# A change to a kernel

A Trainium2 kernel in Tile. Each change is traced through the code before it is run; then its result is given, and at the end why.

## The inputs

From the reference program:

~~~python
D_MODEL = 1024
BATCH = 1
SEQ = 256
DEPTH = 2
GRID_W = 64
HEAD_DIM = 64
NA_HEADS = (D_MODEL // 2) // HEAD_DIM
GQA_Q_HEADS = (D_MODEL // 2) // HEAD_DIM
GQA_KV_HEADS = GQA_Q_HEADS // 4
NA_KH_MAX = 8
NA_KW = 16
ROPE_THETA = 10000.0
Q_BLOCK = 128
NA_WIDTH = NA_HEADS * HEAD_DIM
GQA_WIDTH = GQA_Q_HEADS * HEAD_DIM
KV_WIDTH = GQA_KV_HEADS * HEAD_DIM
MIX_WIDTH = NA_WIDTH + GQA_WIDTH
IN_SPLITS = [NA_WIDTH, NA_WIDTH, NA_WIDTH, GQA_WIDTH, KV_WIDTH, KV_WIDTH]
IN_WIDTH = sum(IN_SPLITS)
IN_SPLIT_POINTS = [int(p) for p in np.cumsum(IN_SPLITS)[:-1]]
MEM_LEN = 256
MEM_HEADS = 4
MEM_HEAD_DIM = 128
MEM_WIDTH = MEM_HEADS * MEM_HEAD_DIM
D_FF = ((8 * D_MODEL // 3 + 127) // 128) * 128
CONV_W = 3
EPS = 1e-6
NEG_INF = -1e30
SSD_HEADS = 16
SSD_HEAD_DIM = 64
SSD_WIDTH = SSD_HEADS * SSD_HEAD_DIM
SSD_GROUPS = 4
SSD_STATE = 128
CONV_K = 4
SSD_CHUNK = 128
CONV_DIM = SSD_WIDTH + 2 * SSD_GROUPS * SSD_STATE
ATT_HEADS = 16
ATT_HEAD_DIM = 64
BAND_BLOCK = 128
def setup_inputs(seed=0):
    out = dict(first_inputs(seed))
    for name, value in second_inputs(seed + 1).items():
        if name != "x":
            out[name + "_2"] = value
    return out
def setup_inputs(seed=0):
    import zlib
    import numpy as np
    out = dict(_drawn_inputs(seed))
    spreads = {}
    factors = {'norm_mix': 4.271,
     'gqa_q_norm': 8.0,
     'gqa_k_norm': 8.0,
     'norm_mem_q': 8.0,
     'norm_mem_kv': 7.56,
     'ffn1_norm_2': 4.058,
     'd_skip_2': 37.256,
     'ssd_norm_2': 12.816,
     'q_norm_2': 22.08,
     'k_norm_2': 77.141,
     'ffn2_norm_2': 5.913,
     'conv_b_2': 3.253,
     'dt_bias_2': 2.711,
     'a_log_2': 3.3}
    for name, (base, spread) in spreads.items():
        noise = np.random.default_rng([zlib.crc32(name.encode()), seed]).standard_normal(out[name].shape)
        drawn = base * np.exp(spread * noise) if base else spread * noise
        out[name] = __import__('jax').numpy.asarray(drawn.astype(out[name].dtype))
    for name, factor in factors.items():
        out[name] = (out[name] * factor).astype(out[name].dtype)
    return out
~~~

## The kernel

This version passes the check below. Parts that the changes do not touch are left out, as marked.

~~~python
from contextlib import ExitStack
import numpy as np
import concourse.bass as bass
import concourse.tile as tile
from concourse import mybir
from concourse._compat import with_exitstack
F32 = mybir.dt.float32
F32R = mybir.dt.float32r
I32 = mybir.dt.int32
AF = mybir.ActivationFunctionType
ALU = mybir.AluOpType
AX = mybir.AxisListType
P = 128
S = 256
D = 1024
L = 2
KD = D // P
DFF = 2816
NF = DFF // P
EPS = 1e-6
NEG = -1e30
MAGIC = float(0x5EF74000)
PF = {}
# ... lines 24 to 33 left out
NPF = _n
RB = {}
# ... lines 36 to 41 left out
NRB = _n
CO = {}
# ... lines 44 to 50 left out
NCO = _n
def constants():
    c = np.zeros((P, NCO), np.float32)
    def put(name, a):
        o, w = CO[name]
        c[:, o : o + w] = np.asarray(a, np.float32).reshape(P, w)
# ... lines 57 to 80 left out
    put("naneg", np.tile(np.where(ok, 0.0, NEG), (2, 1)))
    return c
def expand_rpb(rpb):
    rr, c = np.divmod(np.arange(P), 64)
    j = np.arange(6)
    c2 = np.arange(64)
    off = c2[None, :] - c[:, None]
    inside = np.abs(off) <= 15
    col = np.clip(off, -15, 15) + 15
    row = j[None, :] + 5 - rr[:, None]
    g = rpb[:, :, row[:, :, None], col[:, None, :]]
    g = np.where(inside[None, None, :, None, :], g, rpb.dtype.type(0))
    return np.ascontiguousarray(g.transpose(0, 2, 1, 3, 4)).reshape(L, P, 8 * 6 * 64)
def unit(a, spec):
    kind, name, l, r0, c0 = spec
    if kind == "G":
        (ng, nv), (cg, cv) = name, c0
        both = np.stack([a[ng][l][:, cg : cg + P], a[nv][l][:, cv : cv + P]], 1)
        return both.reshape(KD, P, 2 * P).transpose(1, 0, 2).reshape(P, 2048)
    w = a[name][l]
    if kind == "T":
        z = np.zeros((P, 2048), w.dtype)
        z.reshape(P, 2, KD, P)[:, 0, :, :16] = w[:, c0 : c0 + 16].reshape(KD, P, 16).transpose(1, 0, 2)
        return z
    if kind == "W":
        return w[:, c0 : c0 + 256].reshape(8, P, 256).transpose(1, 0, 2).reshape(P, 2048)
    if kind == "M":
        if name == "w_out" and r0 == 512:
            w, r0 = w[512:].reshape(2, 4, 64, -1).transpose(1, 0, 2, 3).reshape(512, -1), 0
        return w[r0 : r0 + 512, c0 : c0 + 512].reshape(4, P, 512).transpose(1, 0, 2).reshape(P, 2048)
    return w[r0 : r0 + 256, :].reshape(2, P, 1024).transpose(1, 0, 2).reshape(P, 2048)
N_UNITS = 306
LOW = 512
LOOK2, RATE2, RATE3 = 2, 1.0, 1.4
ZC, XC, DTC, QC, KC, VC = 0, 1024, 3072, 3088, 4112, 5136
class Ring:
    N = {"w1": (14, 256), "w2": (7, 640), "rb": (2, 256)}
    def __init__(self, pool):
        self.pool = pool
    def tile(self, shape, dt, tag, name, bufs=None):
        n, size = self.N[tag]
        t = self.pool.tile([P, size], dt, tag=tag, name=name, bufs=n)
        k = int(np.prod(shape[1:]))
        t = t[:, :k]
        if len(shape) == 3:
            t = t.rearrange("p (a b) -> p a b", a=shape[1])
        return t
def run(g):
    for _ in g:
        pass
def weave(main, fill, rate, owed=0.0):
    for _ in main:
        owed += rate
        while owed >= 1:
            next(fill, None)
            owed -= 1
def chain(*gens):
    for g in gens:
        yield from g
@with_exitstack
def two_blocks(ctx: ExitStack, tc: tile.TileContext, specs, x, mem, wall, pf, rowb, fin, rpb, cst, out):
    nc = tc.nc
    V, A, G, T = nc.vector, nc.scalar, nc.gpsimd, nc.tensor
    keep = ctx.enter_context(tc.tile_pool(name="keep", bufs=1))
    wp = ctx.enter_context(tc.tile_pool(name="wp", bufs=4))
    big = ctx.enter_context(tc.tile_pool(name="big", bufs=1))
    wk = Ring(ctx.enter_context(tc.tile_pool(name="wk", bufs=1)))
    sm = ctx.enter_context(tc.tile_pool(name="sm", bufs=2))
    psp = ctx.enter_context(tc.tile_pool(name="psp", bufs=8, space=bass.MemoryType.PSUM))
    def ps(name):
        return psp.tile([P, 512], F32, tag="ps", name=name)
    C = keep.tile([P, NCO], F32, name="C")
    PFt = keep.tile([P, L, NPF], F32, name="PFt")
    RBt = keep.tile([P, L, NRB], F32, name="RBt")
    X = big.tile([P, 2, D], F32, tag="x", name="x_in")
    pfs = pf.rearrange("p (l n) -> p l n", l=L)
    def load_x(q, c, n):
        for tt in range(2):
            q.dma_start(X[:, tt, c : c + n], x[0, tt * P : (tt + 1) * P, c : c + n])
    def load_first():
        nc.scalar.dma_start(C[:, :P], cst[:, :P])
        load_x(nc.sync, 0, 256)
        nc.scalar.dma_start(PFt[:, 0, :8], pfs[:, 0, :8])
        load_x(nc.scalar, 256, 256)
        warm = wk.tile([P, 512], F32, tag="w2", name="warm")
        G.memset(warm, 0.0)
        p = ps("warm")
        for _ in range(3):
            T.matmul(p[:, :S], warm[:, :P], warm[:, :S], start=True, stop=True)
    def load_rest():
        nc.sync.dma_start(PFt[:, 0, 8:], pfs[:, 0, 8:])
        nc.sync.dma_start(C[:, P:], cst[:, P:])
        nc.sync.dma_start(RBt, rowb.rearrange("(o l) n -> o l n", o=1).to_broadcast([P, L, NRB]))
        nc.sync.dma_start(PFt[:, 1, :], pfs[:, 1, :])
    def cc(name):
        o, w = CO[name]
        return C[:, o : o + w]
    ident, ones, gt, le = cc("ident"), cc("ones"), cc("gt"), cc("le")
    def pfc(name, l, i=0, n=1):
        o, _ = PF[name]
        return PFt[:, l, o + i : o + i + n]
    def rbc(name, l):
        o, w = RB[name]
        return RBt[:, l, o : o + w]
    gtr = None
    qm = keep.tile([P, 8, S], F32, name="qm")
    rows = [slice(0, 64), slice(64, 128)]
    ahead = {}
    last_load = [None]
    def wunit(kind, name, l, a, b):
        key = (kind, name, l, a, b)
        if key in ahead:
            return ahead.pop(key)
        u = len(specs)
        specs.append((kind, name, l, a, b))
        hi = wp.tile([P, 2048], F32R, tag="hi", name=f"hi{u}", bufs=3)
        lo = wp.tile([P, 2048], F32R, tag="lo", name=f"lo{u}", bufs=3)
        for c in range(1 if kind == "T" else 2):
            s = slice(c * 1024, (c + 1) * 1024)
            raw = wp.tile([P, 1024], F32, tag="raw", name=f"raw{u}_{c}", bufs=4)
            n = 512 if u == 0 else 1024
            for i in range(0, 1024, n):
                q = slice(c * 1024 + i, c * 1024 + i + n)
                last_load[0] = nc.sync.dma_start(raw[:, i : i + n], wall[u, :, q])
                A.activation(hi[:, q], raw[:, i : i + n], AF.Copy)
            for i in range(0, 1024, LOW):
                q = slice(c * 1024 + i, c * 1024 + i + LOW)
                V.tensor_tensor(lo[:, q], raw[:, i : i + LOW], hi[:, q].bitcast(F32), ALU.subtract)
        return hi, lo
    def mm3(o, st, mv, first, last):
        for i, (a, b) in enumerate(((0, 0), (0, 1), (1, 0))):
            T.matmul(o, st[a], mv[b], start=first and i == 0, stop=last and i == 2)
    def cut(pair, lo, hi):
        return [t[:, lo:hi] for t in pair]
    class Features:
        def __init__(self, nm, tag):
            self.t = [[None] * 2 for _ in range(2)]
            self.nm, self.tag = nm, tag
        def half(self, h):
            if self.t[h][0] is None:
                self.t[h] = [big.tile([P, 4, S], F32R, tag=f"{self.tag}{h}{z}", name=f"{self.tag}{h}{z}_{self.nm}") for z in range(2)]
            return self.t[h]
        def k(self, k, tt=None):
            s = slice(None) if tt is None else slice(tt * P, (tt + 1) * P)
            return [t[:, k % 4, s] for t in self.half(k // 4)]
        def four(self, h, tt):
            return [t[:, :, tt * P : (tt + 1) * P] for t in self.half(h)]
    def wcut(wt, k, j):
        return cut(wt, k * 256 + j * P, k * 256 + (j + 1) * P)
    def gen_W(wt, outs, hT):
        for j in range(2):
            for k in range(KD):
                mm3(outs[j], wcut(wt, k, j), hT.k(k), k == 0, k == KD - 1)
                if k % 2:
                    yield
    def gen_W4(wts, outs, hT):
        for k in range(KD):
            for u in range(2):
                for j in range(2):
                    mm3(outs[2 * u + j], wcut(wts[u], k, j), hT.k(k), k == 0, k == KD - 1)
                yield
    def gen_M(name, l, a, b, outs, xT, k0=0, nk=KD):
        for k in range(nk):
            if k % 4 == 0:
                wt = wunit("M", name, l, a + k * P, b)
            for tt, o in outs:
                mm3(o, xT.k(k0 + k, tt), cut(wt, (k % 4) * 512, (k % 4 + 1) * 512), k == 0, k == nk - 1)
                yield
    def steps(g, n):
        for _ in range(n):
            next(g)
    def rsqrt2(h, n, nm):
        yi = sm.tile([P, 32], I32, tag="nwi", name=f"yi_{nm}")
        y = sm.tile([P, 32], F32, tag="nwy", name=f"y_{nm}", bufs=4)
        t = sm.tile([P, 32], F32, tag="nwt", name=f"t_{nm}")
        V.tensor_scalar(yi[:, :n], h.bitcast(I32), 1, None, ALU.logical_shift_right)
        V.tensor_scalar(y[:, :n].bitcast(I32), yi[:, :n], -1.0, MAGIC, ALU.mult, ALU.add)
        for i in range(3):
            V.tensor_tensor(t[:, :n], y[:, :n], y[:, :n], ALU.mult)
            V.tensor_tensor(t[:, :n], t[:, :n], h, ALU.mult)
            V.scalar_tensor_tensor(y[:, :n], t[:, :n], 1.5, y[:, :n], ALU.subtract, ALU.mult, reverse0=True)
        return y[:, :n]
    def row_r(src, nm):
        ss = sm.tile([P, 2, 2], F32, tag="ss", name=f"ss_{nm}")
        for c in range(2):
            for tt in range(2):
                junk = wk.tile([P, 512], F32, tag="w2", name=f"junk_{nm}{tt}{c}")
                A.activation(junk, src[:, tt, c * 512 : (c + 1) * 512], AF.Square, accum_out=ss[:, c, tt : tt + 1])
        h = sm.tile([P, 32], F32, tag="hh", name=f"h_{nm}")
        V.tensor_tensor(h[:, 0:2], ss[:, 0, :], ss[:, 1, :], ALU.add)
        V.tensor_scalar(h[:, 0:2], h[:, 0:2], 0.5 / D, 0.5 * EPS, ALU.mult, ALU.add)
        return rsqrt2(h[:, 0:2], 2, nm)
    def bcast_r(r, nm, rb):
        dg = wk.tile([P, 2, P], F32, tag="w1", name=f"dg_{nm}")
        for tt in range(2):
            V.tensor_scalar(dg[:, tt, :], ident, r[:, tt : tt + 1], None, ALU.mult)
        p = ps(f"rb_ps_{nm}")
        T.matmul(p[:, :S], ones, dg.rearrange("p a b -> p (a b)"), start=True, stop=True)
        A.copy(rb, p[:, :S])
    class Norm:
        def __init__(self, src, gain, nm, tag="hT"):
            self.src, self.gain, self.nm = src, gain, nm
            self.hT = Features(nm, tag)
            self.started = False
        def start(self):
            if not self.started:
                self.tr(0)
        def tr(self, half):
            self.started = True
            hi, lo = self.hT.half(half)
            for kp in range(2 * half, 2 * half + 2):
                p = ps(f"tr_{self.nm}{kp}")
                for j in range(2):
                    k = 2 * kp + j
                    for tt in range(2):
                        T.transpose(p[:, j * S + tt * P : j * S + (tt + 1) * P], self.src[:, tt, k * P : (k + 1) * P], ident)
                for j in range(2):
                    k = 2 * kp + j
                    g = self.gain(k)
                    A.activation(hi[:, k % 4, :], p[:, j * S : (j + 1) * S], AF.Copy, scale=g)
                    V.scalar_tensor_tensor(lo[:, k % 4, :], p[:, j * S : (j + 1) * S], g, hi[:, k % 4, :].bitcast(F32), ALU.mult, ALU.subtract)
        def stats(self):
            self.r = row_r(self.src, self.nm)
        def bc(self):
            self.rb = wk.tile([P, S], F32, tag="rb", name=f"rb_{self.nm}")
            bcast_r(self.r, self.nm, self.rb)
    def b2(ap, n=2):
        return ap.rearrange("p (o m) -> p o m", o=1).to_broadcast([ap.shape[0], n, ap.shape[1]])
    def bl(ap, m):
        return ap.rearrange("p (n o) -> p n o", o=1).to_broadcast([ap.shape[0], ap.shape[1], m])
    def order(later, earlier):
        tc.add_manual_dep(
            later.ins, earlier.ins.name, mybir.DependencyInfo(mybir.DependencyClass.NoSync, mybir.DependencyReason.DATA),
            reason="order")
    def two(ap):
        return ap.rearrange("p (a b) -> p a b", a=2)
    def split(dst, src):
        A.copy(dst[0], src)
        V.tensor_tensor(dst[1], src, dst[0].bitcast(F32), ALU.subtract)
    def residual(tt, c, p, scale=None):
        s = slice(c * 512, (c + 1) * 512)
        if scale is None:
            V.tensor_tensor(X[:, tt, s], p, X[:, tt, s], ALU.add)
        else:
            V.scalar_tensor_tensor(X[:, tt, s], p, scale, X[:, tt, s], ALU.mult, ALU.add)
    class Pair:
        def __init__(self, hs, at, st, nm, n, kts, scores, soft, v, vcol, w):
            self.__dict__.update(hs=hs, at=at, st=st, nm=nm, n=n, kts=kts, scores=scores, soft=soft, v=v, vcol=vcol, w=w, end=None, mate=None, beside=None)
        def S(self):
            n = self.n
            if self.mate is None:
                p = ps(f"s_{self.nm}")
                at = [p[:, b * n : (b + 1) * n] for b in range(2)]
                for b in range(2):
                    self.scores(at[b], b)
                self.pr = [self.soft(at[b], b) for b in range(2)]
                self.divide()
            elif self.mate is not True:
                both = (self, self.mate)
                p = [ps(f"s{b}_{self.nm}") for b in range(2)]
                for j, x in enumerate(both):
                    for b in range(2):
                        x.scores(p[b][:, j * n : (j + 1) * n], b)
                for j, x in enumerate(both):
                    x.pr = [x.soft(p[b][:, j * n : (j + 1) * n], b) for b in range(2)]
                    x.divide()
        def divide(self):
            rd = sm.tile([P, 2], F32, tag="rd", name=f"rd_{self.nm}", bufs=4)
            V.reciprocal(rd, self.den)
            for b in range(2):
                V.tensor_scalar(self.pr[b][:, : self.n], self.pr[b][:, : self.n], rd[:, b : b + 1], None, ALU.mult)
        def T(self):
            p = ps(f"pt_{self.nm}")
            n = self.n
            for b in range(2):
                for kt in range(self.kts):
                    T.transpose(p[:, b * n + kt * P : b * n + (kt + 1) * P], self.pr[b][:, kt * P : (kt + 1) * P], ident)
            self.pt = wk.tile([P, 512], F32, tag="w2", name=f"pts_{self.nm}")
            A.copy(self.pt[:, : 2 * n], p[:, : 2 * n])
        def V(self):
            st, w, n = self.st, self.w, self.n
            if "po" not in st:
                st["po"] = ps(f"po_{self.nm}")
            both = [(b, kt) for b in range(2) for kt in range(self.kts)]
            if w == 64:
                both.sort(key=lambda x: x[1])
            for b, kt in both:
                r, c = (rows[b], self.at) if w == 64 else (slice(0, P), self.at + b)
                T.matmul(st["po"][r, c * P : (c + 1) * P], self.v[:, kt, self.vcol(b) : self.vcol(b) + w],
                         self.pt[:, b * n + kt * P : b * n + (kt + 1) * P], start=kt == 0, stop=kt == self.kts - 1)
    def attention(nm, nheads, tts, mixT, base, group, keys, scores, soft, v, vcol, apart=1, fours=True):
        w = 512 // group
        pairs = []
        for tt in tts:
            for g0 in range(0, nheads, group):
                st = {}
                firsts = [i for i in range(group) if (i // apart) % 2 == 0]
                for n_, a in enumerate(firsts):
                    hs = (g0 + a, g0 + a + apart)
                    den = sm.tile([P, 2], F32, tag="den", name=f"den_{nm}{tt}{g0}{a}", bufs=4)
                    pairs.append(Pair(
                        hs, n_ if w == 64 else a, st, f"{nm}{tt}_{g0 + a}", keys(tt), keys(tt) // P,
                        lambda o, b, hs=hs, tt=tt: scores(o, hs[b], tt),
                        lambda s, b, hs=hs, tt=tt, den=den: soft(s, hs[b], tt, den[:, b : b + 1], f"{nm}{tt}_{hs[b]}"),
                        v, lambda b, hs=hs: vcol(hs[b]), w))
                    pairs[-1].den = den
                    if fours and n_ % 2:
                        pairs[-2].mate, pairs[-1].mate = pairs[-1], True
                def put(st=st, tt=tt, g0=g0):
                    split(mixT.four(base + g0 * w // 512, tt), st["po"].rearrange("p (a b) -> p a b", a=4))
# ... lines 391 to 393 left out
    def pipeline(pairs, look=1, before_v=None, drain=5, lag=2):
        pend = []
        n = len(pairs)
        for i in range(-look, n + 1):
# ... lines 398 to 407 left out
            if i >= 1:
                pairs[i - 1].V()
                if pairs[i - 1].end:
                    pairs[i - 1].end[0]()
                    pend.append((i + lag, lambda k=pairs[i - 1].end[1]: done.add(k)))
                yield
            while pend and pend[0][0] <= i:
# ... lines 415 to 421 left out
    def after(key, g):
        while key not in done:
            yield
        yield from g
    last_exp = [None]
    def softmax(s, bias, den, nm):
        n = s.shape[1]
        mx = sm.tile([P, 1], F32, tag="nmx", name=f"nmx_{nm}", bufs=6)
        pr = wk.tile([P, 256], F32, tag="w1", name=f"pr_{nm}")
        if bias is None:
            V.tensor_reduce(mx, s, AX.X, ALU.max, negate=True)
            A.activation(pr[:, :n], s, AF.Exp, bias=mx, accum_out=den)
        else:
            sb = wk.tile([P, 256], F32, tag="w1", name=f"sb_{nm}")
            V.tensor_tensor_reduce(out=sb[:, :n], in0=s, in1=bias, scale=-1.0, scalar=3e38, op0=ALU.add, op1=ALU.min, accum_out=mx)
            last_exp[0] = A.activation(pr[:, :n], sb[:, :n], AF.Exp, bias=mx, scale=-1.0, accum_out=den)
        return pr
    def mixer1(l, nrm, nx):
        TCS = big.tile([P, 2, 2, 2, 64], F32, tag="tab", name=f"tab{l}")
        for ci, tn in enumerate(("cos", "sin")):
            src = cc(tn).rearrange("p (t n) -> p t n", t=2)
            for qk, (which, sc) in enumerate((("gqa_q_norm", 0.125), ("gqa_k_norm", 1.0))):
                gain = rbc(which, l)
                gs = sm.tile([P, 64], F32, tag="gs", name=f"gs{tn}{qk}{l}")
                if tn == "cos":
                    V.tensor_scalar(gs, gain, sc, 1.0, ALU.mult, ALU.mult)
                else:
                    g4 = gain.rearrange("p (a b c) -> p a b c", a=2, b=2)
                    s4 = gs.rearrange("p (a b c) -> p a b c", a=2, b=2)
                    for hf in range(2):
                        V.tensor_scalar(s4[:, :, hf, :], g4[:, :, 1 - hf, :], sc, 1.0, ALU.mult, ALU.mult)
                V.tensor_tensor(TCS[:, ci, qk], src, b2(gs), ALU.mult)
        A8 = big.tile([P, 2, D], F32, tag="b8a", name=f"A8{l}")
        G8 = big.tile([P, 2, D], F32, tag="b8b", name=f"G8{l}")
# ... lines 456 to 458 left out
        p = [ps(f"gq{l}{tt}") for tt in range(2)]
        g = gen_M("w_in", l, 0, 1536, list(enumerate(p)), nrm.hT)
        nrm.start()
        steps(g, 4)
# ... lines 463 to 466 left out
        for tt in range(2):
            A.activation(gr[:, tt, 0:512], p[tt], AF.Copy, scale=r[:, tt : tt + 1])
        wt = wunit("W", "w_in", l, 0, 2048)
        p = ps(f"gkv{l}")
        for tt in range(2):
            for k in range(KD):
                mm3(p[:, tt * S : (tt + 1) * S], nrm.hT.k(k, tt), cut(wt, k * 256, (k + 1) * 256), k == 0, k == KD - 1)
        for tt in range(2):
            A.activation(gr[:, tt, 512:768], p[:, tt * S : (tt + 1) * S], AF.Copy, scale=r[:, tt : tt + 1])
        nrm.bc()
        rb = nrm.rb
        ssq = sm.tile([P, 2, 10], F32, tag="ssq", name=f"ssq{l}")
        for tt in range(2):
            sq = wk.tile([P, 640], F32, tag="w2", name=f"sq{l}{tt}")
            A.activation(sq, gr[:, tt, 0:640], AF.Square)
            V.tensor_reduce(ssq[:, tt, :], sq.rearrange("p (h d) -> p h d", d=64), AX.X, ALU.add)
        h_ = sm.tile([P, 32], F32, tag="hh", name=f"h_g{l}")
# ... lines 484 to 486 left out
        for tt in range(2):
            qn = wk.tile([P, 640], F32, tag="w2", name=f"qn{l}{tt}")
            V.tensor_tensor(qn.rearrange("p (h d) -> p h d", d=64), gr[:, tt, 0:640].rearrange("p (h d) -> p h d", d=64),
                            bl(f[:, tt * 10 : (tt + 1) * 10], 64), ALU.mult)
            t1 = wk.tile([P, 640], F32, tag="w2", name=f"t1{l}{tt}")
            t2 = wk.tile([P, 640], F32, tag="w2", name=f"t2{l}{tt}")
            def v5(ap, nh):
                return ap.rearrange("p (h a b c) -> p h a b c", h=nh, b=2, c=16)
# ... lines 495 to 508 left out
        for u in range(2):
            p = ps(f"naq{l}{u}")
            run(gen_W(wunit("W", "w_in", l, 0, u * 256), [p[:, 0:S], p[:, S:]], nrm.hT))
            V.scalar_tensor_tensor(qm[:, 2 * u : 2 * u + 2, :], two(p), 0.125, b2(rb), ALU.mult, ALU.mult)
        def turn_gqa():
            pk = ps(f"gkt{l}")
            for tt in range(2):
                t1 = roped[tt]
                pq = ps(f"gqt{l}{tt}")
                for i in range(4):
                    T.transpose(pq[:, i * P : (i + 1) * P], t1[:, i * P : (i + 1) * P], ident)
                T.transpose(pk[:, tt * P : (tt + 1) * P], t1[:, 512:640], ident)
                A.copy(qm[:, 4:8, tt * P : (tt + 1) * P], pq.rearrange("p (a b) -> p a b", a=4))
            A.copy(gkT, pk[:, :S])
        for u in range(2):
            p = ps(f"nak{l}{u}")
            g = gen_W(wunit("W", "w_in", l, 0, 512 + u * 256), [p[:, 0:S], p[:, S:]], nrm.hT)
            if u == 1:
                steps(g, 5)
# ... lines 528 to 530 left out
        for kg in range(2):
            ahead["M", "w_in", l, kg * 512, 1024] = wunit("M", "w_in", l, kg * 512, 1024)
        TB = big.tile([P, 8, 384], F32, tag="b12", name=f"TB{l}")
        order(nc.sync.dma_start(TB, rpb[l].rearrange("p (h n) -> p h n", h=8)), last_load[0])
        def mask_bias(h):
            t = TB[:, h, :].rearrange("p (j c) -> p j c", c=64)
            V.tensor_tensor(t, t, b2(cc("naneg"), 6), ALU.add)
        def values():
            p = [ps(f"nav{l}{tt}") for tt in range(2)]
            yield from gen_M("w_in", l, 0, 1024, list(enumerate(p)), nrm.hT)
            for tt in range(2):
                A.activation(nv[:, tt, :], p[tt], AF.Copy, scale=r[:, tt : tt + 1])
            done.add(f"nv{l}")
        mixT = Features(f"a{l}", "mix")
        def gqa_scores(o, h, tt):
            e = rows[h // 4]
            T.matmul(o, qm[e, 4 + h % 4, tt * P : (tt + 1) * P], gkT[e], start=True, stop=True)
        def na_scores(o, h, tt):
            e = rows[h % 2]
            T.matmul(o, qm[e, h // 2, tt * P : (tt + 1) * P], nkT[e, h // 2, :], start=True, stop=True)
        def na_bias(h, tt):
            return TB[:, h, (2 - 2 * tt) * 64 : (2 - 2 * tt) * 64 + S]
        full = lambda tt: S
        gqa = attention(f"gq{l}", 8, (0, 1), mixT, 1, 8, full, gqa_scores,
                        lambda s, h, tt, den, nm: softmax(s, None, den, nm), gr, lambda h: 640 + (h // 4) * 64, apart=4)
        for h, x in enumerate(gqa):
            x.beside = lambda h=h: mask_bias(h)
        na = attention(f"na{l}", 8, (0, 1), mixT, 0, 8, full, na_scores,
                       lambda s, h, tt, den, nm: softmax(s, na_bias(h, tt), den, nm), nv, lambda h: h * 64)
        units_g = []
        def half_g(tt):
            for c in range(2):
                p = ps(f"wg{l}{c}{tt}")
                if tt == 0:
                    units_g.append(wunit("M", "w_out", l, 512, c * 512))
                for k in range(4):
                    mm3(p, mixT.k(4 + k, tt), cut(units_g[c], k * 512, (k + 1) * 512), k == 0, k == 3)
                    yield
                residual(tt, c, p)
        units = []
        def half_n(tt, c):
            p = ps(f"wn{l}{c}{tt}")
            if tt == 0:
                units.append(wunit("M", "w_out", l, 0, c * 512))
            for k in range(4):
                mm3(p, mixT.k(k, tt), cut(units[c], k * 512, (k + 1) * 512), k == 0, k == 3)
                if k % 2:
                    yield
            residual(tt, c, p)
# ... lines 580 to 589 left out
    r_mem = keep.tile([P, 2], F32, name="r_mem")
    rb_mem = keep.tile([P, S], F32, name="rb_mem")
    def memory1(l, nrm, nx):
        A8 = big.tile([P, 2, D], F32, tag="b8a", name=f"Am{l}")
        M8 = big.tile([P, 2, D], F32, tag="b8c", name=f"M8{l}")
# ... lines 595 to 597 left out
        MEM = big.tile([P, 2, D], F32, tag="b12", name=f"MEM_{l}")
        nc.sync.dma_start(MEM, mem[0].rearrange("(t p) d -> p t d", p=P))
        mn = Norm(MEM, lambda k: pfc("norm_mem_kv", l, k), f"mem{l}", "mix")
        p = [ps(f"mq{l}{j}") for j in range(4)]
        g = gen_W4([wunit("W", "w_mem_q", l, 0, u * 256) for u in range(2)], [a[:, :S] for a in p], nrm.hT)
        nrm.start()
        steps(g, 4)
# ... lines 605 to 617 left out
        for u in range(2):
            p = ps(f"mk{l}{u}")
            run(gen_W(wunit("W", "w_mem_kv", l, 0, u * 256), [p[:, 0:S], p[:, S:]], mn.hT))
            if l == 0 and u == 0:
                bcast_r(r_mem, "mem", rb_mem)
            V.tensor_tensor(mkT[:, 2 * u : 2 * u + 2, :], two(p), b2(rb_mem), ALU.mult)
        def values():
            p = [ps(f"mv{l}{tt}") for tt in range(2)]
            yield from gen_M("w_mem_kv", l, 0, 512, list(enumerate(p)), mn.hT)
            for tt in range(2):
                A.activation(mv[:, tt, :], p[tt], AF.Copy, scale=r_mem[:, tt : tt + 1])
        def scores(o, h, tt):
            T.matmul(o, mq[:, h, tt * P : (tt + 1) * P], mkT[:, h, :], start=True, stop=True)
        vals = values()
        steps(vals, 4)
        mixT = Features(f"m{l}", "mix")
        pairs = attention(f"me{l}", 4, (0, 1), mixT, 0, 4, lambda tt: S, scores,
                          lambda s, h, tt, den, nm: softmax(s, None, den, nm), mv, lambda h: h * P, fours=False)
        units = []
        def half(tt, c):
            p = ps(f"mo{l}{c}{tt}")
            if tt == 0:
                units.append(wunit("M", "w_mem_o", l, 0, c * 512))
            for k in range(4):
                mm3(p, mixT.k(k, tt), cut(units[c], k * 512, (k + 1) * 512), k == 0, k == 3)
                if k % 2:
                    yield
            residual(tt, c, p)
        def ready():
            run(vals)
# ... lines 648 to 655 left out
        run(g)
    def ffn(nrm, nx, names, cols, down_name, l, nm, act, scale, bc_at=2):
        aT = Features(f"f{nm}", "mix")
        acc = []
# ... lines 660 to 666 left out
        def next_unit():
            wt = wunit(*seq.pop(0))
            if seq:
                ahead[seq[0]] = wunit(*seq[0])
            return wt
        def up(f):
            p = ps(f"up{nm}_{f}")
            run(gen_W(next_unit(), [p[:, 0:S], p[:, S:]], hT))
            return f, two(p)
        def up_first():
            p = [ps(f"up{nm}_{f}{z}")[:, :S] for f in range(2) for z in range(2)]
            g = gen_W4([next_unit() for f in range(2)], p, hT)
            nrm.start()
            steps(g, 4)
            nrm.tr(1)
            nrm.stats()
            run(g)
            return [(0, p[0:2]), (1, p[2:4])]
        def finish(f, p):
            split(aT.k(f % 8), act(f, p))
        def down(g):
# ... lines 688 to 690 left out
            for c in range(2):
                for tt in range(2):
# ... lines 693 to 697 left out
                    if g == NF // 2 - 1:
                        residual(tt, c, acc[tt][c], scale)
        held = up_first()
        if bc_at == 2:
# ... lines 702 to 714 left out
    def conv_ffn(l, nrm, nx):
        def act(f, p):
            rb = nrm.rb
            u = wk.tile([P, 2, 259], F32, tag="w2", name=f"ub{l}_{f}")
# ... lines 719 to 726 left out
            for z in range(2):
                ft = f + z * NF
                wc = [pfc("conv_w", l, j * 44 + ft) for j in range(3)]
                t = wk.tile([P, S], F32, tag="w1", name=f"cv{z}_{l}_{f}")
                A.activation(t, u[:, z, 1:257], AF.Identity, bias=pfc("conv_b", l, ft), scale=wc[1])
                V.scalar_tensor_tensor(t, u[:, z, 0:256], wc[0], t, ALU.mult, ALU.add)
                V.scalar_tensor_tensor(t, u[:, z, 2:258], wc[2], t, ALU.mult, ALU.add)
# ... lines 734 to 738 left out
    def swiglu(l, nrm, nx, which, bc_at=2):
        nm = f"{which}{l}"
        def act(f, p):
            rb = nrm.rb
            u = wk.tile([P, 2, S], F32, tag="w2", name=f"u2_{nm}_{f}")
# ... lines 744 to 748 left out
            sg = wk.tile([P, S], F32, tag="w1", name=f"sg_{nm}_{f}")
            A.activation(sg, u[:, 0, :], AF.Silu)
            a = wk.tile([P, S], F32, tag="w1", name=f"a_{nm}_{f}")
# ... lines 752 to 754 left out
    def mixer2(l, nrm, nx):
        nm = f"b{l}"
        kT = big.tile([P, 8, S], F32, tag="b8c", name=f"kT_{nm}")
        vv = big.tile([P, 2, D], F32, tag="b8b", name=f"v_{nm}")
        qg = sm.tile([P, 1], F32, tag="qg", name=f"qg_{nm}")
        V.tensor_scalar(qg, pfc("q_norm_2", l), 0.125, None, ALU.mult)
        def normed(z, c, p):
            ssq = sm.tile([P, 16], F32, tag="ssq2", name=f"ssq_{nm}{z}{c}")
            for tt in range(2):
                sq = wk.tile([P, 512], F32, tag="w2", name=f"sq_{nm}{z}{c}{tt}")
                A.activation(sq, p[tt], AF.Square, scale=nrm.r[:, tt : tt + 1])
                V.tensor_reduce(ssq[:, tt * 8 : (tt + 1) * 8], sq.rearrange("p (h d) -> p h d", d=64), AX.X, ALU.add)
            h_ = sm.tile([P, 32], F32, tag="hh", name=f"h_{nm}{z}{c}")
# ... lines 768 to 771 left out
            for tt in range(2):
                n_ = wk.tile([P, 512], F32, tag="w2", name=f"n_{nm}{z}{tt}{c}")
# ... lines 774 to 777 left out
        def turned(z, c, n_):
            for tt in range(2):
                p = ps(f"qkT{nm}{z}{tt}{c}")
                for i in range(4):
                    T.transpose(p[:, i * P : (i + 1) * P], n_[tt][:, i * P : (i + 1) * P], ident)
                p3 = p.rearrange("p (a b) -> p a b", a=4)
                ts_ = slice(tt * P, (tt + 1) * P)
                if z == 0:
                    A.activation(qm[:, 4 * c : 4 * c + 4, ts_], p3, AF.Copy, scale=qg)
                else:
                    A.activation(kT[:, 4 * c : 4 * c + 4, ts_], p3, AF.Copy, scale=pfc("k_norm_2", l))
        pend = []
        for z, col in enumerate((QC, KC)):
# ... lines 791 to 805 left out
        for c in range(2):
            p = [ps(f"v{nm}{c}{tt}") for tt in range(2)]
            run(gen_M("w_in_2", l, 0, VC + c * 512, list(enumerate(p)), hT))
            for tt in range(2):
                A.activation(vv[:, tt, c * 512 : (c + 1) * 512], p[tt], AF.Copy, scale=r[:, tt : tt + 1])
            if pend:
                turned(*pend.pop(0))
            if c == 0:
                pd = ps(f"dt{nm}")
                wt = wunit("T", "w_in_2", l, 0, DTC)
                for k in range(KD):
                    mm3(pd[:, :S], cut(wt, k * P, (k + 1) * P), hT.k(k), k == 0, k == KD - 1)
                df = wk.tile([P, S], F32, tag="w1", name=f"df_{nm}")[:16]
# ... lines 819 to 822 left out
        for tt in range(2):
            T.transpose(pd[:, tt * 16 : (tt + 1) * 16], df[:, tt * P : (tt + 1) * P], ident[:16, :16])
        def st(tag, n=32, bufs=1):
            return sm.tile([P, n], F32, tag=tag, name=f"{tag}_{nm}", bufs=bufs)
        dx, ax, e_, z_, w_, dt, adt = (st(f"dt{i}") for i in range(7))
        V.tensor_tensor(two(dx), two(pd[:, :32]), b2(rbc("dt_bias_2", l)), ALU.add)
        adh = sm.tile([P, 32], F32R, tag="adh", name=f"adh_{nm}", bufs=1)
# ... lines 830 to 849 left out
        def scores(o, h, tt):
            e = rows[h % 2]
            T.matmul(o, qm[e, h // 2, tt * P : (tt + 1) * P], kT[e, h // 2, : P * (tt + 1)], start=True, stop=True)
        def soft(s, h, tt, den, nm_):
            n = P * (tt + 1)
            return softmax(s, dlog[:, P * tt : P * tt + n], den, nm_)
        mixT = Features(nm, "mix")
        pairs = attention(f"d{nm}", 16, (0, 1), mixT, 0, 8, lambda tt: P * (tt + 1), scores, soft, vv, lambda h: h * 64)
        xs3 = big.tile([P, 3, D], F32, tag="b12", name=f"xs_{nm}")
        xs, xd0 = xs3[:, 0:2, :], xs3[:, 2, :]
        BC = big.tile([P, 8, S], F32, tag="b8a", name=f"BC_{nm}")
        late = []
        def conv():
            for n, u in enumerate((4, 5, 6, 7, 0, 1, 2, 3)):
# ... lines 864 to 870 left out
                p = ps(f"xb{nm}{u}")
                g = gen_W(wunit("W", "w_in_2", l, 0, XC + u * 256), [p[:, 0:S], p[:, S:]], hT)
                for i, _ in enumerate(g):
                    if i == 7 and late:
                        late.pop(0)()
                    yield
                cb = wk.tile([P, 2, 259], F32, tag="w2", name=f"cb{nm}_{u}")
# ... lines 878 to 880 left out
                for j in range(2):
                    ft = 2 * u + j
                    wc = [pfc("conv_w_2", l, i * 16 + ft) for i in range(4)]
                    t = BC[:, ft - 8, :] if u >= 4 else wk.tile([P, S], F32, tag="w1", name=f"xc_{nm}_{ft}")
                    A.activation(t, cb[:, j, 3:259], AF.Identity, bias=pfc("conv_b_2", l, ft), scale=wc[3])
                    for i in range(3):
                        V.scalar_tensor_tensor(t, cb[:, j, i : i + 256], wc[i], t, ALU.mult, ALU.add)
                    ts.append(t)
                def turn(u=u, ts=ts):
                    pt = ps(f"xsT{nm}{u}")
                    for j in range(2):
                        for tt in range(2):
                            T.transpose(pt[:, tt * S + j * P : tt * S + (j + 1) * P], ts[j][:, tt * P : (tt + 1) * P], ident)
                    A.copy(xs[:, :, u * 256 : (u + 1) * 256], two(pt))
# ... lines 895 to 899 left out
        def h16(ap):
            return ap.rearrange("p (h d) -> p h d", h=16)
        for i in range(2):
            order(A.activation(BC[:, 4 * i : 4 * i + 4, :], BC[:, 4 * i : 4 * i + 4, :], AF.Silu), last_exp[0])
        zs = big.tile([P, 2, D], F32, tag="b8c", name=f"zs_{nm}")
        wo = {}
        def gate_proj():
            for c in range(2):
                p = [ps(f"z{nm}{c}{tt}") for tt in range(2)]
                yield from gen_M("w_in_2", l, 0, ZC + c * 512, list(enumerate(p)), hT)
                for tt in range(2):
                    A.activation(zs[:, tt, c * 512 : (c + 1) * 512], p[tt], AF.Copy, scale=r[:, tt : tt + 1])
        def out_part(xT, row, h, first, last, mid=None):
            for c in range(2):
                wt = wunit("M", "w_out_2", l, row + h * 512, c * 512)
                for tt in range(2):
                    if (c, tt) not in wo:
# ... lines 917 to 919 left out
                    for k in range(4):
                        mm3(wo[c, tt], xT.k(4 * h + k, tt), cut(wt, k * 512, (k + 1) * 512), first and k == 0, last and k == 3)
                        yield
                    if last:
                        residual(tt, c, wo[c, tt])
        xdt = big.tile([P, 2, D], F32, tag="b8b", name=f"xdt_{nm}")
        cb3 = big.tile([P, 3, 4, P], F32, tag="b6", name=f"cb_{nm}")
# ... lines 927 to 929 left out
        def turn_y(q):
            hi, lo = yT.half(q)
            for kp in range(2):
                p = ps(f"yT{nm}{q}{kp}")
# ... lines 934 to 937 left out
                for j in range(2):
                    g = pfc("ssd_norm_2", l, 4 * q + 2 * kp + j)
                    d = [t[:, 2 * kp + j, :] for t in (hi, lo)]
                    A.activation(d[0], p[:, j * S : (j + 1) * S], AF.Copy, scale=g)
                    V.scalar_tensor_tensor(d[1], p[:, j * S : (j + 1) * S], g, d[0].bitcast(F32), ALU.mult, ALU.subtract)
        def ssd():
# ... lines 944 to 948 left out
            def times_dt(tt):
                V.tensor_tensor(h16(xdt[:, tt, :]), h16(xs[:, tt, :]), bl(dt[:, tt * 16 : (tt + 1) * 16], 64), ALU.mult)
            def times_d(tt):
                V.tensor_tensor(h16(xs[:, tt, :]), h16(xs[:, tt, :]), bl(rbc("d_skip_2", l), 64), ALU.mult)
# ... lines 953 to 961 left out
            def decay(g, c):
                ar = [wk.tile([P, 4, P], F32R, tag="w2", name=f"ar{z}_{nm}{c}{g}") for z in range(2)]
                p = ps(f"sg{nm}{c}{g}")
                for z, a in enumerate((adh.bitcast(F32), adl)):
                    V.tensor_tensor(ar[z], b2(le, 4), bl(a[:, c * 16 + 4 * g : c * 16 + 4 * g + 4], P), ALU.mult)
                    T.matmul(p, gtr, ar[z].rearrange("p a b -> p (a b)"), start=z == 0, stop=z == 1)
                lm = wk.tile([P, 4, P], F32, tag="w2", name=f"lm_{nm}{c}{g}")
                last_exp[0] = A.activation(lm.rearrange("p a b -> p (a b)"), p, AF.Exp)
                V.tensor_tensor(lm, lm, b2(cbm[:, c, g, :], 4), ALU.mult)
                return lm
            def across(q):
                s = slice(q * 512, (q + 1) * 512)
                p = ps(f"yo{nm}{q}")
                for g_ in range(2 * q, 2 * q + 2):
                    T.matmul(p[:, (g_ % 2) * 256 : (g_ % 2 + 1) * 256], cbx[:, g_, :], xd0[:, g_ * 256 : (g_ + 1) * 256], start=True, stop=True)
                t = wk.tile([P, 512], F32, tag="w2", name=f"yo_{nm}{q}")
                V.tensor_tensor(t.rearrange("p (h d) -> p h d", h=8), p.rearrange("p (h d) -> p h d", h=8),
                                bl(dec[:, 16 + 8 * q : 24 + 8 * q], 64), ALU.mult)
                V.tensor_tensor(xs[:, 1, s], xs[:, 1, s], t, ALU.add)
# ... lines 981 to 995 left out
                yield
                q = g // 2
                if (c, q) not in yp:
                    yp[c, q] = ps(f"y{nm}{c}{q}")
                for j in range(4):
                    h = 4 * g + j
                    T.matmul(yp[c, q][:, (h % 8) * 64 : (h % 8 + 1) * 64], lms[g, c][:, j, :], xdt[:, c, h * 64 : (h + 1) * 64], start=True, stop=True)
                yield
                if g % 2:
                    s = slice(q * 512, (q + 1) * 512)
                    V.tensor_tensor(y[:, c, s], yp[c, q], xs[:, c, s], ALU.add)
        def gate(q):
            ssg = sm.tile([P, 2, 2], F32, tag="ssg", name=f"ssg_{nm}{q}")
            s = slice(q * 512, (q + 1) * 512)
            for c in range(2):
                order(A.activation(zs[:, c, s], zs[:, c, s], AF.Silu), last_exp[0])
                V.tensor_tensor(y[:, c, s], y[:, c, s], zs[:, c, s], ALU.mult)
                for g_ in range(2):
                    junk = wk.tile([P, 512], F32, tag="w2", name=f"junk_{nm}{c}{q}{g_}")
                    o = q * 512 + g_ * 256
                    A.activation(junk[:, :256], y[:, c, o : o + 256], AF.Square, accum_out=ssg[:, c, g_ : g_ + 1])
            h_ = sm.tile([P, 32], F32, tag="hh", name=f"h_y{nm}{q}")
            V.tensor_scalar(two(h_[:, 0:4]), ssg, 0.5 / 256, 0.5 * EPS, ALU.mult, ALU.add)
            fy = rsqrt2(h_[:, 0:4], 4, f"y{nm}{q}")
            for c in range(2):
                y3 = y[:, c, s].rearrange("p (g d) -> p g d", g=2)
                V.tensor_tensor(y3, y3, bl(fy[:, 2 * c : 2 * c + 2], 256), ALU.mult)
        fill = chain(gate_proj(), out_part(mixT, 1024, 0, True, False))
        weave(ssd(), fill, RATE3)
        run(fill)
        gate(0)
        gate(1)
        g = out_part(mixT, 1024, 1, False, False)
        steps(g, 10)
        turn_y(0)
        run(g)
        g = out_part(yT, 0, 0, False, False)
        steps(g, 8)
        turn_y(1)
        run(g)
        run(out_part(yT, 0, 1, False, True, lambda: nx.tr(0)))
    def norm_of(name, l, nm):
        return Norm(X, lambda k: pfc(name, l, k), nm)
    class Final(Norm):
        def tr(self, half):
            if half == 0:
                self.gf = sm.tile([P, KD], F32, tag="gf", name="gf", bufs=1)
                V.tensor_tensor(self.gf, pfc("norm_final", 0, 0, KD), pfc("ffn1_norm_2", 0, 0, KD), ALU.mult)
                self.gain = lambda k: self.gf[:, k : k + 1]
            super().tr(half)
        def stats(self):
            FIN = big.tile([P, D], F32, tag="b6", name="FIN")
            nc.sync.dma_start(FIN, fin.rearrange("(o n) -> o n", o=1).to_broadcast([P, D]))
            r1 = row_r(X, "fin")
            for tt in range(2):
                V.scalar_tensor_tensor(X[:, tt, :], X[:, tt, :], r1[:, tt : tt + 1], FIN, ALU.mult, ALU.mult)
            super().stats()
            V.tensor_tensor(self.r, self.r, r1, ALU.mult)
    load_first()
    first = norm_of("norm_mix", 0, "a0")
    first.start()
    ahead[("M", "w_in", 0, 0, 1536)] = wunit("M", "w_in", 0, 0, 1536)
    load_x(nc.sync, 512, 512)
    ahead[("M", "w_in", 0, 512, 1536)] = wunit("M", "w_in", 0, 512, 1536)
    load_rest()
    gtr = keep.tile([P, P], F32R, name="gtr")
    A.copy(gtr, gt)
    plan = []
    for l in range(L):
        plan.append((mixer1, l, norm_of("norm_mix", l, f"a{l}") if l else first, ()))
        plan.append((memory1, l, norm_of("norm_mem_q", l, f"m{l}"), ()))
        plan.append((conv_ffn, l, norm_of("norm_ffn", l, f"f{l}"), ()))
    for l in range(L):
        first = Final(X, None, "s10") if l == 0 else norm_of("ffn1_norm_2", l, f"s1{l}")
        plan.append((swiglu, l, first, ("ffn1", 4 if l == 0 else 2)))
        plan.append((mixer2, l, norm_of("mix_norm_2", l, f"b{l}"), ()))
        plan.append((swiglu, l, norm_of("ffn2_norm_2", l, f"s2{l}"), ("ffn2",)))
    for i, (phase, l, nrm, more) in enumerate(plan):
        phase(l, nrm, plan[i + 1][2] if i + 1 < len(plan) else None, *more)
    for c in range(2):
        for tt in range(2):
            nc.sync.dma_start(out[0, tt * P : (tt + 1) * P, c * 512 : (c + 1) * 512], X[:, tt, c * 512 : (c + 1) * 512])
def _feature_tiles(a):
    return a.reshape(-1, P).T
def kernel(**inputs):
    import concourse.bacc as bacc
    from concourse.bass_utils import run_bass_kernel_spmd as run
    a = {k: np.asarray(v) for k, v in inputs.items()}
    pf = np.empty((P, L, NPF), np.float32)
    rowb = np.empty((L, NRB), np.float32)
    for l in range(L):
        for name, (o, w) in PF.items():
            v = a[name] if name == "norm_final" else a[name][l]
            if name in ("q_norm_2", "k_norm_2"):
                pf[:, l, o] = np.concatenate([v, v])
            elif name in ("conv_w", "conv_w_2"):
                n = v.shape[1] // P
                for i in range(v.shape[0]):
                    pf[:, l, o + i * n : o + (i + 1) * n] = _feature_tiles(v[i])
            else:
                pf[:, l, o : o + w] = _feature_tiles(v)
        for name, (o, w) in RB.items():
            rowb[l, o : o + w] = a[name][l]
    nc = bacc.Bacc("TRN2", target_bir_lowering=False, num_devices=1)
    arrays = {
        "x": a["x"], "mem": a["mem"], "wall": None, "pf": pf.reshape(P, L * NPF), "rowb": rowb,
        "fin": a["norm_final"], "rpb": expand_rpb(a["na_rpb"]), "cst": constants(),
    }
    args = []
    for name, v in arrays.items():
        shape = (N_UNITS, P, 2048) if v is None else v.shape
        args.append(nc.dram_tensor(f"in_{name}", shape, F32, kind="ExternalInput").ap())
    out = nc.dram_tensor("out_0", (1, S, D), F32, kind="ExternalOutput").ap()
    specs = []
    with tile.TileContext(nc) as tc:
        with tc.manual_schedule(engines={mybir.EngineType.PE}):
            two_blocks(tc, specs, *args, out)
    assert len(specs) == N_UNITS, len(specs)
    wall = np.empty((N_UNITS, P, 2048), np.float32)
    for u, spec in enumerate(specs):
        wall[u] = unit(a, spec)
    arrays["wall"] = wall
# ... lines 1118 to 1120 left out
~~~

## The check

Each version is built for the chip and then run in the instruction-level simulator with its race detector on. The run must end, and the outputs must be finite and agree with the reference within bounds. A version can fail by a data race, a semaphore race, a deadlock, NaN or inf, wrong values, a read of memory that it has not written, or a refusal by the build. The simulator fills memory that was never written with NaN and refuses most reads of bytes that still belong to an earlier tile. Tile gives a tile its slot at its first write; tiles of one tag take their slots in the order in which the code first writes them, while other ready work may be reordered; a deadlock over slots is found when the kernel is built.

## Change 1, to the kernel above

~~~diff
--- before.py
+++ after.py
@@ -161,9 +161,9 @@
         nc.scalar.dma_start(C[:, :P], cst[:, :P])
         load_x(nc.sync, 0, 256)
         nc.scalar.dma_start(PFt[:, 0, :8], pfs[:, 0, :8])
-        load_x(nc.scalar, 256, 256)
         warm = wk.tile([P, 512], F32, tag="w2", name="warm")
         G.memset(warm, 0.0)
+        A.activation(warm[:, 256:], warm[:, 256:], AF.Square)
         p = ps("warm")
         for _ in range(3):
             T.matmul(p[:, :S], warm[:, :P], warm[:, :S], start=True, stop=True)
@@ -187,7 +187,7 @@
     rows = [slice(0, 64), slice(64, 128)]
     ahead = {}
     last_load = [None]
-    def wunit(kind, name, l, a, b):
+    def wunit(kind, name, l, a, b, between=None):
         key = (kind, name, l, a, b)
         if key in ahead:
             return ahead.pop(key)
@@ -202,6 +202,9 @@
             for i in range(0, 1024, n):
                 q = slice(c * 1024 + i, c * 1024 + i + n)
                 last_load[0] = nc.sync.dma_start(raw[:, i : i + n], wall[u, :, q])
+                if between:
+                    between()
+                    between = None
                 A.activation(hi[:, q], raw[:, i : i + n], AF.Copy)
             for i in range(0, 1024, LOW):
                 q = slice(c * 1024 + i, c * 1024 + i + LOW)
@@ -260,12 +263,14 @@
             V.tensor_tensor(t[:, :n], t[:, :n], h, ALU.mult)
             V.scalar_tensor_tensor(y[:, :n], t[:, :n], 1.5, y[:, :n], ALU.subtract, ALU.mult, reverse0=True)
         return y[:, :n]
-    def row_r(src, nm):
+    def row_r(src, nm, behind=None):
         ss = sm.tile([P, 2, 2], F32, tag="ss", name=f"ss_{nm}")
         for c in range(2):
             for tt in range(2):
                 junk = wk.tile([P, 512], F32, tag="w2", name=f"junk_{nm}{tt}{c}")
-                A.activation(junk, src[:, tt, c * 512 : (c + 1) * 512], AF.Square, accum_out=ss[:, c, tt : tt + 1])
+                a = A.activation(junk, src[:, tt, c * 512 : (c + 1) * 512], AF.Square, accum_out=ss[:, c, tt : tt + 1])
+                if behind:
+                    order(a, behind)
         h = sm.tile([P, 32], F32, tag="hh", name=f"h_{nm}")
         V.tensor_tensor(h[:, 0:2], ss[:, 0, :], ss[:, 1, :], ALU.add)
         V.tensor_scalar(h[:, 0:2], h[:, 0:2], 0.5 / D, 0.5 * EPS, ALU.mult, ALU.add)
@@ -282,6 +287,7 @@
             self.src, self.gain, self.nm = src, gain, nm
             self.hT = Features(nm, tag)
             self.started = False
+            self.behind = None
         def start(self):
             if not self.started:
                 self.tr(0)
@@ -297,10 +303,10 @@
                 for j in range(2):
                     k = 2 * kp + j
                     g = self.gain(k)
-                    A.activation(hi[:, k % 4, :], p[:, j * S : (j + 1) * S], AF.Copy, scale=g)
+                    self.last = A.activation(hi[:, k % 4, :], p[:, j * S : (j + 1) * S], AF.Copy, scale=g)
                     V.scalar_tensor_tensor(lo[:, k % 4, :], p[:, j * S : (j + 1) * S], g, hi[:, k % 4, :].bitcast(F32), ALU.mult, ALU.subtract)
         def stats(self):
-            self.r = row_r(self.src, self.nm)
+            self.r = row_r(self.src, self.nm, self.behind)
         def bc(self):
             self.rb = wk.tile([P, S], F32, tag="rb", name=f"rb_{self.nm}")
             bcast_r(self.r, self.nm, self.rb)
@@ -1053,8 +1059,11 @@
             V.tensor_tensor(self.r, self.r, r1, ALU.mult)
     load_first()
     first = norm_of("norm_mix", 0, "a0")
-    first.start()
-    ahead[("M", "w_in", 0, 0, 1536)] = wunit("M", "w_in", 0, 0, 1536)
+    def between():
+        load_x(nc.sync, 256, 256)
+        first.start()
+        first.behind = first.last
+    ahead[("M", "w_in", 0, 0, 1536)] = wunit("M", "w_in", 0, 0, 1536, between)
     load_x(nc.sync, 512, 512)
     ahead[("M", "w_in", 0, 512, 1536)] = wunit("M", "w_in", 0, 512, 1536)
     load_rest()
~~~

### Trace

1. The diff, hunk by hunk.
   - `load_first` drops `load_x(nc.scalar, 256, 256)` (X columns 256..511, both tt) and adds an in-place ACT Square on `warm[:, 256:]` (pool wk, tag w2).
   - `wunit` gains the parameter `between`, called once after the first raw DMA.
   - `row_r` gains `behind`, adding an `order` edge to each of four Squares.
   - `Norm.__init__` gains `self.behind = None`.
   - `tr` stores `self.last`. `stats` passes `self.behind`.
   - At the top level, `first.start()` moves into `between()`, with the moved load on `nc.sync`. The first `wunit` call receives it.
   - No shape, pool tag or buffer count changes.

2. The added Square. `warm` is `wk.tile([P, 512], F32, tag="w2")`, which Ring cuts to columns 0..511 of a 640-column slot. `G.memset(warm, 0.0)` writes all 512. The Square reads and writes columns 256..511, 256 fp32 per partition. Are any of those bytes unwritten when read? No: the memset is traced first and covers them, and Tile puts a wait from GpSimd to ScalarE. The result is 0 squared, finite. The operand is SBUF fp32 on ScalarE, which reads and writes SBUF, with unit step. Input and output are the identical region, the form also taken by `A.activation(zs[:, c, s], zs[:, c, s], AF.Silu)`.

3. Does the Square collide with the warm matmuls? They read `warm[:, :P]` and `warm[:, :S]`, that is columns 0..127 and 0..255. Columns 256..511 do not overlap those, so neither order matters. The slot is released only after all accessors, the Square included, so the next holder of that w2 slot waits for ACT as well. The Square's only input dependency is the memset, so it cannot hold the slot for ever. Its ACT neighbours are the DMA issues for `C[:, :P]` and `PFt[:, 0, :8]` before it; neither touches warm.

4. The moved X load. The readers of X columns 256..511 must be traced after it. Trace order at the top level is now: `load_first()` (X columns 0..255 on sync), construction of `first`, then `wunit("M", "w_in", 0, 0, 1536, between)`. Inside it, `key in ahead` is false since `ahead` is empty, so u = 0, and hi0 and lo0 are named. At c = 0, n = 512, i = 0: the DMA writes `raw[:, 0:512]`, then `between()` runs: `load_x(nc.sync, 256, 256)` writes `X[:, 0, 256:512]` and `X[:, 1, 256:512]`, then `first.start()`.

5. What does `first.start()` read? `started` is False, so `tr(0)`: kp = 0 and 1, k = 0..3, transposing `self.src[:, tt, k*P:(k+1)*P]`, columns 0..511. Columns 0..255 come from the load in `load_first`, 256..511 from the load one line earlier. For k = 2, tt = 1 the read is columns 256..383 of row block 1, written by the tt = 1 DMA. Tile records both as read-after-write, so the PE waits for the full completion of each load. `ident` is `cc("ident")`; its CO offset lies in unprinted lines. Neither `C[:, :P]` nor its place before the transposes has changed. The gains `pfc("norm_mix", 0, k)` likewise still come from a PFt load traced before. Columns 512..1023 are loaded by `load_x(nc.sync, 512, 512)` after the first wunit, before mixer1 is traced, so the stats and `tr(1)` follow their writer.

6. Is the name `first` bound when `between` runs? It is assigned one line above the def, in the same function, and `between` is called at once. The later rebinding of `first` in the plan loop comes after mixer1's entry has been built. `first.last` is set by `tr(0)` on each of four `(kp, j)` trips; the final one is k = 3. So the attribute exists before `first.behind = first.last`.

7. Repeated calls. After the first call `between = None` rebinds wunit's parameter, so i = 512 and c = 1 do not call again. The hook does not enter `wunit`, so `u` and `specs` are not disturbed. `specs` still receives the 1536 unit first and then 512/1536, so the count is kept and wall rows match. `last_load[0]` is set only by weight loads; `load_x` does not touch it.

8. Could nesting disturb slots? Before the hook, raw0_0 has its first write; hi0 and lo0 do not. Inside the hook the first writes are hT00 and hT01 (tags of their own) and two `ps` tiles. After it come hi0 and lo0. In the earlier text hT came before raw; these tags share no slots, so within each tag the first-write order is unchanged: ps goes warm, tr_a00, tr_a01; raw goes 0_0, 0_1, 1_0, 1_1. raw has 4 buffers and hi and lo have 3, so these two units fit without any release. raw0_0 is still live through the hook, since its activation and subtract are traced after it, and its release depends on them.

9. PE order, which is manual. It was warm ×3, then eight transposes, then the `gen_M` matmuls in mixer1. The hook's transposes are still the only PE work between warm and mixer1, because `wunit` issues none. Does any transpose wait on something that waits on later PE work? It waits on X, C and PSUM slots, 3 of 8 used. The sync queue carries raw's first half ahead of the X load, with no slot wait. That closes.

10. The order edges. `order(a, behind)` reads `later.ins` and `earlier.ins.name`. Both are results of `A.activation`. A result with `accum_out` already supplies `.ins` as `last_exp[0]`, and a plain result is already used as `later`. The edge is NoSync, ACT to ACT, from the k = 3 copy to Squares traced in mixer1. Is a cycle possible? The copy depends on transposes, gain and hT slots, all traced before; the Squares depend on X, junk slots and `ss`. No path leads from the copy back to a Square. No data wait was replaced by this edge: Square reads of X keep their own waits on the loads.

11. Do the edges upset the w2 ring? The four junk tiles are first written in code order; delaying all four behind an earlier-traced instruction keeps that order. Earlier w2 holder `warm` needs memset, ACT and PE, none of which follow a Square of stats.

12. Other users of `stats`. `Final` inherits `__init__`, so `behind` is None; its `row_r(X, "fin")` takes the default. The other norms also have None, so `if behind:` adds nothing. Lines 463 to 466 of mixer1 are left out, but they receive the same object, whose `start()` returns early with `started` True, as before.

13. Values. The data loaded into X is the same, hi and lo have the same formulas, and `p` from warm has no reader in the printed lines. Nothing numerical changes.

14. Weighing. No fault was met on any schedule. The riskiest new access is the transposes' read of `X[:, tt, 256:512]` inside the hook, closed by `load_x(nc.sync, 256, 256)` standing before `first.start()` in `between`. Second is the Square on `warm[:, 256:]`, closed by the full memset. What remains is the small chance that a manual edge onto an accumulating activation behaves unusually. The forecast is that this version passes.

Verdict before the run: it passes the check (chance of passing: 95 in 100).

### Result

The version passed the check. It also gave the right result on a Trainium2 chip.

## Why change 1 passed

A near version produced NaN or inf:

~~~text
NonfiniteError: tr_a01_104 has 32768 nan elements, 100%
~~~

From that version to this one:

~~~diff
--- before.py
+++ after.py
@@ -1060,7 +1060,9 @@
     load_first()
     first = norm_of("norm_mix", 0, "a0")
-    first.start()
-    first.behind = first.last
-    ahead[("M", "w_in", 0, 0, 1536)] = wunit("M", "w_in", 0, 0, 1536, lambda: load_x(nc.sync, 256, 256))
+    def between():
+        load_x(nc.sync, 256, 256)
+        first.start()
+        first.behind = first.last
+    ahead[("M", "w_in", 0, 0, 1536)] = wunit("M", "w_in", 0, 0, 1536, between)
     load_x(nc.sync, 512, 512)
     ahead[("M", "w_in", 0, 512, 1536)] = wunit("M", "w_in", 0, 512, 1536)
~~~

The fragile place is the read of `X[:, tt, 256:512]`. `tr(0)` transposes k = 0 to 3, and for kp = 1 the sources are `self.src[:, tt, k * P : (k + 1) * P]` with k = 2 and 3, columns 256 to 511. The change removes `load_x(nc.scalar, 256, 256)` from `load_first`, so another write must be traced before those transposes. In `between`, `load_x(nc.sync, 256, 256)` stands before `first.start()`, so Tile sees a write followed by a read and makes the PE wait for the DMAs.

The near version called `first.start()` first and loaded the columns only inside the later `wunit` call. The transposes then read bytes nobody had written, and the load was ordered behind them as a write after a read. The message fits: `tr_a01` is the PSUM tile of kp = 1, the only one fed by those columns. Its 32768 NaN elements equal 128 × 256, the size of one `p[:, j * S : (j + 1) * S]`; that this slice is the access reported is likely. `tr_a00` reads columns 0 to 255, loaded in `load_first`, and is not named.

The deciding rule is that Tile builds dependencies in traced order. It comes from Tile's per-instruction tracking, with the simulator's NaN fill making a breach visible.

The trace in hindsight. The forecast was right. Steps 4 and 5 decided it: the load of columns 256 to 511 is traced before `first.start()`, and k = 2 and 3 read exactly those columns. The counts hold on recount: eight transposes (2 kp × 2 j × 2 tt), four raw tiles in 4 buffers, three of 8 PSUM slots used. Step 5 rested on left-out offsets for `ident` and for the `norm_mix` gains within `PFt[:, 0, :8]`, and step 12 on left-out lines of `mixer1`. The result settles these for this version, as well as the remaining doubt in step 14 about an `order` edge onto an activation with `accum_out`.

To carry over. When a load is moved into a later call or a hook, list the columns that each following transpose reads and check that the load is traced before the first of them, since Tile orders a late load behind the read instead of ahead of it.
